# Bidirectional chunked delta-rule state layer with convolution, gating and output projection

A Trainium2 kernel in Tile, and a series of changes to it. Each change is traced through the code, then its result is given.

Phase 1 forms the projections with split high and low float32r parts, and `triangles` stores per-chunk triangular products to the DRAM tensors `S["at"]` and `S["lo"]`. Phase 2 walks 17 stages of eight chunks for each of two directions: `partL` loads operands, `partW`, `partU` and `partB` prepare the `g.E` matrices of the next stage, and `partS` carries the state through eight steps. All of these but `partL` are Python generators interleaved by token lists such as `ROUND`, so the traced order fixes which write a read sees, and `O.line` chains the TensorE instructions of phase 2 in that order. Phase 3 multiplies `S["mixT"]` by the output weights, adds the input and normalizes, and its first steps are slipped into the last stages of phase 2. Tiles with equal tags share `bufs` slots, and an earlier tile's accesses must end before the first write of a later tile that takes its slot.

## The inputs

The reference program's inputs, by name, type and shape:

~~~text
x_prompt: float32 [1, 128, 1024]
x_sample: float32 [1, 2048, 1024]
c: float32 [1, 1024]
state_wkv: float32 [1, 1, 2, 8, 64, 64]
c_ctx: float32 [1024]
w_ada: float32 [1, 1024, 3072]
b_ada: float32 [1, 3072]
norm_g: float32 [1, 1024]
w_in: float32 [1, 1024, 4096]
shift_mu: float32 [1, 3, 512]
decay_w0: float32 [1, 2, 512]
decay_down: float32 [1, 2, 1024, 64]
decay_up: float32 [1, 2, 64, 512]
iclr_bias: float32 [1, 2, 512]
iclr_down: float32 [1, 2, 1024, 64]
iclr_up: float32 [1, 2, 64, 512]
kk_scale: float32 [1, 512]
ka_scale: float32 [1, 512]
bonus_rk: float32 [1, 512]
gn_w: float32 [1, 512]
gn_b: float32 [1, 512]
conv_w: float32 [1, 3, 512]
w_out: float32 [1, 1024, 1024]
final_g: float32 [1024]
~~~

## The kernel

This version passes the check below. Parts that the changes do not touch are left out, as marked.

~~~python
import numpy as np
from contextlib import ExitStack
import concourse.bass as bass
from concourse import mybir
from concourse.masks import make_identity
F32 = mybir.dt.float32
F32R = mybir.dt.float32r
BF16 = mybir.dt.bfloat16
AF = mybir.ActivationFunctionType
ALU = mybir.AluOpType
PSUM = bass.MemoryType.PSUM
DRAM = bass.MemoryType.DRAM
NT = 2176
NCTX = 128
BLK = [(0, 384), (384, 384), (768, 384), (1152, 384), (1536, 384), (1920, 256)]
THIRD = [(0, 1), (2, 3), (4, 5)]
DEC = 0.6065306597126334
V_MU, V_W0, V_IB, V_KK, V_KA, V_RK, V_GW, V_GB, V_CW, V_NG, V_BSH, V_BSC, V_C, V_CC = (
    0, 12, 20, 28, 32, 36, 40, 44, 48, 60, 68, 76, 84, 92)
NV = 100
D_MU1, D_MUH, D_W0H, D_IBH, D_KA2, D_RKQ, D_GWH, D_GBH, D_CWH = 0, 12, 24, 32, 40, 44, 48, 52, 56
ND = 68
class Ctx:
    pass
def place(d, h):
    x = 1 - h if d == 0 else h
    return slice(x * 64, x * 64 + 64)
class Pool:
    def __init__(self, K, name, side, bufs=1, space=None):
        kw = dict(space=space) if space else {}
        self.cm = K.tc.tile_pool(name=name, bufs=bufs, side=side, reuse_waits="tile", **kw)
        self.tile = self.cm.__enter__().tile
    def close(self):
        self.cm.__exit__(None, None, None)
def phase1(K):
    nc, tc, A, S = K.nc, K.tc, K.A, K.S
    V, G, P, T = nc.vector, nc.gpsimd, nc.scalar, nc.tensor
# ... lines 38 to 44 left out
    pmm = Pool(K, "pmm", "left", 5, PSUM)
    pax = Pool(K, "pax", "right", 3, PSUM)
    idt = cp.tile([128, 128], F32, name="idt")
    make_identity(nc, idt)
    vec = cp.tile([128, NV], F32, name="vec")
    nc.sync.dma_start(vec[:], A["vec"])
    ones = tp.tile([128, 128], F32, tag="pv", name="ones", bufs=1)
    nc.sync.dma_start(ones[:], A["cst"][:, 0:128])
    onr = cp.tile([128, 128], F32R, name="onr")
    V.tensor_copy(onr[:], ones[:])
    onf = cp.tile([128, 128], F32R, name="onf")
    V.tensor_scalar(onf[:], ones[:], 0.0, 1.0, ALU.mult, ALU.add)
    smask = ca.tile([128, 384], BF16, name="smask")
    eps = cp.tile([128, 1], F32, name="eps")
    V.memset(eps[:], 1e-6)
    nln2 = cp.tile([128, 1], F32, name="nln2")
    V.memset(nln2[:], -0.6931471805599453)
    dv = cp.tile([128, ND], F32, name="dv")
    def ts(o, i, s1, s2=None, o0=ALU.mult, o1=ALU.add, eng=V):
        if s2 is None:
            eng.tensor_scalar(o, i, s1, None, o0)
        else:
            eng.tensor_scalar(o, i, s1, s2, o0, o1)
# ... lines 68 to 75 left out
    def vcol(i):
        return vec[:, i:i + 1]
    def dcol(i):
        return dv[:, i:i + 1]
    def load_up():
        raw = ta_.tile([128, 2, 2, 512], F32, tag="x", name="upraw", bufs=1)
        for h in range(2):
            nc.sync.dma_start(raw[h * 64:h * 64 + 64], A["wup"].rearrange("n (d p) c -> p n d c", d=2))
        parts = ca.tile([128, 8, 512], F32R, tag="upx", name="ups")
# ... lines 85 to 92 left out
    def load_w(cb):
        w = wp.tile([128, 2, 8, 128], F32R, tag="w", name=f"w{cb}_{K.u()}", bufs=4)
# ... lines 95 to 97 left out
        raw = wp.tile([128, 8, 128], F32, tag="wr", name=f"wr{cb}_{K.u()}", bufs=2)
# ... lines 99 to 103 left out
        return w
    def run(gen):
        for _ in gen:
            pass
    def make_h(j, x):
        t0, n = BLK[j]
        xt, rt = x
        hh = (hr if j in (0, 3) else hl).tile([128, 2, 8, 384], F32R, tag="h", name=f"h{j}")
# ... lines 112 to 123 left out
    def dense(w, hh, n, nm):
        ps = pmm.tile([128, 384], F32, tag="mm", name=f"mm{nm}_{K.u()}")
        products(ps, w, hh, n, range(8))
        return ps
    def products(ps, w, hh, n, ks):
        for k in ks:
            T.matmul(ps[:, :n], w[:, 0, k], hh[:, 0, k, :n], start=k == 0, stop=False)
            T.matmul(ps[:, :n], w[:, 0, k], hh[:, 1, k, :n], start=False, stop=False)
            K.dense = T.matmul(ps[:, :n], w[:, 1, k], hh[:, 0, k, :n], start=False, stop=k == 7).ins
    sc = cp.tile([128, 8, 2], F32, name="silu_c")
    th = tp.tile([128, 8, 2], F32, tag="silth", name="silth")
# ... lines 135 to 139 left out
    def load_x(j, pool=ta_, tag="x"):
        t0, n = BLK[j]
        xt = pool.tile([128, 8, 384], F32, tag=tag, name=f"x{j}")
        nc.sync.dma_start(xt[:, :, :n], A["xt"].rearrange("(k p) t -> p k t", p=128)[:, :, t0:t0 + n])
        return xt
    scp = cp.tile([128, 8, 32], F32, name="scp")
    G.memset(scp[:], 0.0)
    V.tensor_copy(scp[:, :, 0:2], sc[:])
    sel = cp.tile([128, 2], F32, name="sel")
    nc.sync.dma_start(sel[:], A["cst"][:, 512:514])
    def mod_rows(ps, wt, ks):
        for i, k in enumerate(ks):
            q = 32 * (k % 4)
            T.matmul(ps[q:q + 32, :], scp[:, k, :], wt[:, i, :], start=k < 4, stop=k >= 4)
    def parts_of(t_, n, nm, eng):
        hi = ta_.tile([128, 384], F32R, tag="hsh", name=f"hsh{nm}", bufs=1)
        lo = ta_.tile([128, 384], F32R, tag="vt", name=f"hsl{nm}", bufs=1)
        P.copy(hi[:, :n], t_[:, :n])
        eng.tensor_tensor(lo[:, :n], t_[:, :n], hi[:, :n].bitcast(F32), ALU.subtract)
        return hi, lo
    def part_sum(o, t_, n, nm, eng=G):
        hi, lo = parts_of(t_, n, nm, eng)
        ps = pax.tile([128, 384], F32, tag="ax", name=f"ps{nm}")
        T.matmul(ps[:, :n], o[:], hi[:, :n], start=True, stop=False)
        T.matmul(ps[:, :n], o[:], lo[:, :n], start=False, stop=True)
        return ps
    def norm(*a):
        run(norm_steps(*a))
        return xb[a[0]]
    def norm_steps(j, xt, eng=G):
        t0, n = BLK[j]
        acc = ta_.tile([128, 384], F32, tag="kk" if j == 1 else "nrm", name=f"ssq{j}", bufs=1)
        P.activation(acc[:, :n], xt[:, 0, :n], AF.Square)
        for k in range(1, 8):
            sq = ta_.tile([128, 384], F32, tag="t", name=f"sqx{j}_{k}", bufs=2)
# ... lines 175 to 184 left out
    hsl = [hr.tile([128, 8, 512], F32, tag="h", name="wadas0")]
    hsl += [hl.tile([128, 12, 512], F32, tag="h", name=f"wadas{i}") for i in range(1, 3)]
# ... lines 187 to 190 left out
    def first_products(ws, ks):
        n = BLK[0][1]
        if ks[0] == 0:
            psf.extend(pmm.tile([128, 384], F32, tag="mm", name=f"mmf{i}_{K.u()}") for i in range(len(ws)))
        for ps, w in zip(psf[-len(ws):], ws):
            products(ps, w, hs[0], n, ks)
    psm = {}
    for i, b in enumerate((0, 2, 1, 3)):
        pr = pmm.tile([128, 512], F32, tag="mm", name=f"psrow{b}")
# ... lines 200 to 210 left out
        rows = tp.tile([128, 512], F32, tag="pv", name=f"modrow{b}", bufs=1)
        V.tensor_copy(rows[:], pr[:])
        hf = b % 2
        if hf not in psm:
            psm[hf] = pax.tile([128, 8, 2], F32, tag="ax", name=f"psmod{hf}")
        for cb in range(4):
            T.matmul(psm[hf][:, b // 2 * 4 + cb, :], rows[:, cb * 128:(cb + 1) * 128], sel[:], start=True, stop=True)
        if b >= 2:
            gs = cp.tile([128, 4, 2], F32, name=f"gs{hf}")
            sh = cp.tile([128, 4, 2], F32, name=f"sh{hf}")
# ... lines 221 to 236 left out
    NRAW = 2
    rawl = [cp.tile([128, 6, 66], F32, name=f"rawl{i}") for i in range(NRAW)]
    rawc = [cp.tile([128, 130], F32, name=f"rawc{i}") for i in range(1)]
# ... lines 240 to 245 left out
    NPP = 1
    pp = [[ca.tile([128, 6, 65], F32, name=f"pp{d}_{i}") for i in range(NPP)] for d in range(2)]
# ... lines 248 to 250 left out
    carry = cp.tile([128, 2, 3, 64], F32, name="vcarry")
    cnt = dict(raw=0, rawc=0, pp=0)
    def rot(lst, key):
        i = cnt[key]
        cnt[key] = i + 1
        return lst[i % len(lst)]
    def lat_off(j):
        return 128 if j == 0 else 0
    def shifted(ps, j, mi, g, nm, bufs=2):
        t0, n = BLK[j]
        lo = lat_off(j)
        R = (n - lo) // 64
        rp = rot(rawl, "raw")
        P.copy(rp[:, :R, 1:65], ps[:, lo:n].rearrange("p (r c) -> p r c", c=64))
        q1 = tp.tile([128, 384], F32, tag="q1", name=f"q1{nm}_{K.u()}", bufs=2)
        P.activation(q1[:, :n], ps[:, :n], AF.Identity, scale=dcol(D_MU1 + mi * 4 + g))
        s = tp.tile([128, 384], F32, tag="sh", name=f"sh{nm}_{K.u()}", bufs=2)
        G.tensor_tensor(s[:, lo:n].rearrange("p (r c) -> p r c", c=64), rp[:, :R, 0:64], rp[:, :R, 2:66], ALU.add)
        if lo:
            rc = rot(rawc, "rawc")
            P.copy(rc[:, 1:129], ps[:, 0:128])
            V.tensor_tensor(s[:, 0:128], rc[:, 0:128], rc[:, 2:130], ALU.add)
        o = ta_.tile([128, 384], F32, tag="or" if nm == "v" else f"o{nm}", name=f"o{nm}_{K.u()}", bufs=bufs)
        V.scalar_tensor_tensor(o[:, :n], s[:, :n], dcol(D_MUH + mi * 4 + g), q1[:, :n], ALU.mult, ALU.add)
        return o
    def spill(name, g, j, t_, nm):
        t0, n = BLK[j]
        nc.sync.dma_start(S[name][g * 128:(g + 1) * 128, t0:t0 + n], t_[:, :n])
    pcsum = {}
    npair = [0, 0]
    spare = []
    def pair():
        npair[0] += 1
        nm = f"pair{npair[0]}"
        if late and npair[0] % 2:
            return wp.tile([128, 2, 384], F32, tag="wr", name=nm, bufs=2)
        return ta_.tile([128, 2, 384], F32, tag="sp", name=nm, bufs=2)
    def spill2(d, k, g, j, t_):
        t0, n = BLK[j]
        nc.sync.dma_start(S[f"ops{d}"][k:k + 2, g * 128:(g + 1) * 128, t0:t0 + n].rearrange("k p t -> p k t"), t_[:, :, :n])
    def staging(t_):
        npair[1] += 1
        if len(late) == 1:
            return wp.tile([128, 384], F32, tag="wr", name=f"stage{npair[1]}", bufs=2)
        if late:
            k = npair[1] % 8 * 384
            return spare[0][:, k:k + 384]
        return t_
    def triangles(g, j, todo):
        t0, n = BLK[j]
        nch, c0 = n // 64, t0 // 64
        ps = [pax.tile([128, 6, 64], F32, tag="ax", name=f"psA{g}_{j}_{x[0]}") for x in todo]
        for u in range(nch):
            us = slice(u * 64, u * 64 + 64)
            for h in range(2):
                r = slice(h * 64, h * 64 + 64)
                for p_, (d, al, be, _) in zip(ps, todo):
                    x, y = (be, al) if d == 0 else (al, be)
                    T.matmul(p_[place(d, h), u, :], x[r, us], y[r, us], start=True, stop=True)
        for p_, (d, _, _, t_) in zip(ps, todo):
            o = t_[:, :].rearrange("p (k u i) -> p k u i", k=2, i=32)
            P.copy(o[:, :, :nch], p_[:, :nch].rearrange("p u (k i) -> p k u i", k=2))
            for r in (slice(32, 64), slice(96, 128)):
                K.mark = P.copy(o[r, 0, :nch], p_[r, :nch, 32:64]).ins
            nc.sync.dma_start(S["at"][d, g, c0:c0 + nch].rearrange("u s b j i -> (s b j) u i"), o[:, 0, :nch])
            nc.sync.dma_start(S["lo"][d, g * 128:g * 128 + 128, c0:c0 + nch], o[:, 1, :nch])
    def mixA(g, j, ws, hh, lw, pre):
        t0, n = BLK[j]
        nch = n // 64
        c0, pc0 = t0 // 64, BLK[j - j % 2][0] // 64
        if j % 2 == 0:
            pcsum[g] = tp.tile([128, 2, 12], F32, tag="pcs", name=f"pcs{g}_{j}", bufs=2)
        pcs = pcsum[g]
        tl = lambda tag, b=1: (tp if tag == "sg" else ta_).tile([128, 384], F32, tag=tag, name=f"{tag}_{g}_{j}_{K.u()}", bufs=b)
        wk, wr_ = ws
        psk, psr = pre or (None, None)
        kS = shifted(psk or dense(wk, hh, n, "k"), j, 1, g, "k", 1)
        sq = tl("sq")
        P.activation(sq[:, :n], kS[:, :n], AF.Square, scale=vcol(V_KK + g))
# ... lines 330 to 336 left out
        V.tensor_tensor(kkn[:, :n], kk[:, :n], n2[:, :n], ALU.mult)
        rS = shifted(psr or dense(wr_, hh, n, "r"), j, 0, g, "r", 1)
        kds, todo = [], []
        for d in range(2):
            cs = slice(g * 128, g * 128 + 128)
            def lup(which):
                ps = pmm.tile([128, 384], F32, tag="mm", name=f"up{which}_{K.u()}")
                hi, lo = up[which, d]
                x = lw[which * 2 + d]
                T.matmul(ps[:, :n], hi[:, cs], x[:, :n], start=True, stop=False)
                T.matmul(ps[:, :n], lo[:, cs], x[:, :n], start=False, stop=True)
                return ps
            psw = lup(0)
# ... lines 350 to 358 left out
            c3 = c[:, :n].rearrange("p (a b) -> p a b", b=64)
            P.activation(pt[:, :nch, 1 - d:65 - d], c3, AF.Exp)
            P.activation(c[:, :n], c[:, :n], AF.Exp, bias=nln2[:], scale=-1.0)
            psa = lup(1)
# ... lines 363 to 394 left out
    def gateA(g, j, ws, hh, bsum):
        t0, n = BLK[j]
        nch = n // 64
        tl = lambda tag, b=1: (tp if tag == "sg" else ta_).tile([128, 384], F32, tag=tag, name=f"{tag}_{g}_{j}_{K.u()}", bufs=b)
        wv, wg = ws
        vS = shifted(dense(wv, hh, n, "v"), j, 2, g, "v", 1)
        psv = pax.tile([128, 3, 128], F32, tag="ax", name=f"psv{g}_{j}")
        for i in range(n // 128):
            T.transpose(psv[:, i, :], vS[:, i * 128:(i + 1) * 128], idt[:])
        vt = (wp if late else ta_).tile([128, 3, 128], F32, tag="wr" if late else "vt", name=f"vt{g}_{j}", bufs=2 if late else 1)
# ... lines 405 to 409 left out
        mn = ta_.tile([128, 3, 2], F32, tag="vmean", name=f"vmean{g}_{j}", bufs=1)
# ... lines 411 to 424 left out
    def convB(g, j, ws, hh):
        t0, n = BLK[j]
        lo = lat_off(j)
        R = (n - lo) // 64
# ... lines 429 to 431 left out
        ct = tp.tile([128, 384], F32, tag="q1", name=f"ct{g}_{j}", bufs=2)
# ... lines 433 to 435 left out
        def taps(o, prev, mid, nxt):
            ts(o, mid, cw[1])
            if prev is not None:
                V.scalar_tensor_tensor(o, prev, cw[0], o, ALU.mult, ALU.add)
            if nxt is not None:
                V.scalar_tensor_tensor(o, nxt, cw[2], o, ALU.mult, ALU.add)
        o = tp.tile([128, 7, 64], F32, tag="ob", name=f"ob{g}_{j}", bufs=2)
# ... lines 443 to 453 left out
        pv = tp.tile([128, 8, 64], F32, tag="pv", name=f"pv{g}_{j}", bufs=1)
# ... lines 455 to 471 left out
    def gateB(g, j, ws, hh, conv):
# ... lines 473 to 475 left out
        R = (n - lo) // 64
# ... lines 477 to 479 left out
        sg = tp.tile([128, 384], F32, tag="sg", name=f"sgb{g}_{j}", bufs=2)
# ... lines 481 to 483 left out
        bsv = tp.tile([128, 7, 64], F32, tag="pv", name=f"bsv{g}_{j}", bufs=1)
# ... lines 485 to 499 left out
    def gate_rows():
        for b in range(2):
            pr = pmm.tile([128, 512], F32, tag="mm", name=f"psgr{b}")
            for k2 in range(4):
                wt = wp.tile([128, 2, 512], F32, tag="wr", name=f"wgate{b}{k2}", bufs=2)
# ... lines 505 to 507 left out
            rows = tp.tile([128, 512], F32, tag="pv", name=f"gaterow{b}", bufs=1)
# ... lines 509 to 511 left out
            pg = pmm.tile([2, 512], F32, tag="mm", name=f"psgate{b}")
            T.matmul(pg[:], sel[:], rows[:], start=True, stop=True)
            gr = tp.tile([2, 512], F32, tag="pv", name=f"gate{b}", bufs=1)
# ... lines 515 to 518 left out
    def lora_down(j, wd, wi, pre):
        n = BLK[j][1]
        nm = j % 2
        lw = [ta_.tile([128, 384], F32R, tag=f"lw{i}_{nm}", name=f"lw{i}_{j}") for i in range(4)]
        for which, (w, fn) in enumerate(((wd, AF.Tanh), (wi, AF.Copy))):
            ps = pre[which] if pre else dense(w, hs[j], n, f"l{which}")
            f = tp.tile([128, 384], F32, tag="q1", name=f"lf{which}_{j}", bufs=2)
# ... lines 526 to 532 left out
    def coming(j, j2):
        yield from norm_steps(j, load_x(j))
        yield from make_h(j, xb[j])
        yield from norm_steps(j2, load_x(j2))
    for t3, js in enumerate(THIRD):
# ... lines 538 to 542 left out
        WA, WB = ((4, 0), (8, 12)), ((20, 24), (28, 16))
        early = gate_rows() if t3 == 0 else iter(())
        def prepare(j):
            if j not in hs:
                if t3 == 0:
                    pre[0] = psf[2:]
                    mraw = ta_.tile([128, 384], F32, tag="t", name="smaskraw", bufs=2)
                    nc.sync.dma_start(mraw[:], A["cst"][:, 128:512])
                    V.tensor_copy(smask[:], mraw[:])
                run(make_h(j, xb[j]))
            lws[j] = lora_down(j, wd, wi, psf[:2] if j == 0 else None)
# ... lines 554 to 580 left out
        def partB(g, j, h, wb):
            if h == 0:
                conv[g, j] = convB(g, j, wb, hs[j])
            else:
                gateB(g, j, wb, hs[j], conv.pop((g, j)))
# ... lines 586 to 589 left out
        if t3 == 2:
            spare.append(ta_.tile([128, 3072], F32, tag="x", name="stages", bufs=1))
            early = K.ahead1(hr.tile([128, 6144], F32, tag="h", name="inv"))
        for g in range(4):
            turn(0, g, (g, 0) if t3 < 2 else {1: (0, 0), 3: (0, 1)}.get(g))
            turn(1, g, (g, 1) if t3 < 2 else None)
        run(more)
        run(early)
        if t3 == 2:
            for p in (pax, ta_, hr, ca):
                p.close()
            early = K.early()
            for g in (1, 2, 3):
                for h in range(2):
                    wb = [load_w(cb + g) for cb in WB[h]]
                    for j in js:
                        partB(g, j, h, wb)
                        next(early, None)
        for _ in early:
            pass
    for p in (pmm, tp, hl, wp, cp):
        p.close()
def layout(I):
# ... lines 613 to 632 left out
    cst[:, 128:512] = (np.arange(384) % 64 != 0).astype(np.float32)
    return dict(x=x, xt=xt, win=win, wup=wup, wada=wada, vec=vec, cst=cst)
SCR = {}
for _d in range(2):
    SCR[f"ops{_d}"] = (4, 512, NT)
SCR.update(pc=(512, 2, 34), vt=(4, 64, 34, 128), sg=(512, NT), q=(512, NT), mixT=(1024, NT))
NST = 17
LA = 3
ROUND = "f b L L u U S b S b U S b S b B L L T S B S B S B S B".split()
ROUND_END = "f b L L u U S b S b U S b b S B L L T S B S B S B S B B".split()
ROUND_LAST = "S b S b S b S b".split()
def phase2(K):
    nc, tc, A, S = K.nc, K.tc, K.A, K.S
    V, G, P, T = nc.vector, nc.gpsimd, nc.scalar, nc.tensor
    D = nc.sync.dma_start
    B = Ctx()
    O = Ctx()
    O.line = False
    O.n = 0
    O.scaled = O.last = O.solved = None
    H = (slice(0, 64), slice(64, 128))
    def setup_first():
        O.r0 = Pool(K, "p2r0", "right")
        O.rI = Pool(K, "p2rI", "right")
        O.fg = Pool(K, "p2fg", "right")
        O.pm = Pool(K, "p2m", "right", 2, PSUM)
        O.p2 = None
        one = O.r0.tile([128, 706], F32, name="consts")
        D(one[:], A["one"])
        B.mF = one[:, 0:256].rearrange("p (i t) -> p i t", t=128)
        B.mE, B.mG = [one[:, k:k + 128].rearrange("p (i t) -> p i t", t=64) for k in (256, 384)]
        B.I2, B.idt, B.hm = one[:, 512:576], one[:, 576:704], one[:, 704:706]
        B.ops, B.low = {}, {}
        stage_place(O.r0, 0)
        B.hold = [O.r0.tile([128, 2, 8, 64], F32, tag=f"o2{d}", name=f"o2{d}", bufs=1) for d in range(2)]
        B.fg = [O.fg.tile([128, 2, 3, 2, 8, 64], F32, name=f"fg{d}") for d in range(2)]
# ... lines 669 to 672 left out
        B.zb = O.r0.tile([128, 2, 8, 64], F32, tag="zb", name="zb", bufs=1)
    def stage_place(pool, i):
        B.ops[i] = [pool.tile([128, 2, 8, 64], F32, tag=f"o{i}{d}", name=f"o{i}{d}", bufs=1) for d in range(2)]
        B.low[i] = pool.tile([128, 2, 8, 32], F32, tag=f"a{i}", name=f"a{i}", bufs=1)
    def spare(name, dt, tag):
        pool = O.rI if tag == "ab" else O.l1 if tag[:2] in ("ab", "o1", "o3") else O.r0
        return pool.tile([128, 1024], dt, tag=tag, name=name, bufs=1)
    def setup_rest():
        D = P.dma_start
        O.l0 = Pool(K, "p2l0", "left")
        O.l1 = Pool(K, "p2l1", "left")
        O.p2 = Pool(K, "p2s", "left", 3, PSUM)
        O.pS = Pool(K, "p2S", "left", 3, PSUM)
        cp = O.l0
        vec = cp.tile([128, 4], F32, name="vec2")
        D(vec[:], A["vec"][:, V_GW:V_GW + 4])
        B.gwh = cp.tile([128, 4], F32, name="gwh")
        V.tensor_scalar(B.gwh[:], vec[:], 0.5, None, ALU.mult)
        B.geps = cp.tile([128, 1], F32, name="geps")
        V.memset(B.geps[:], 64e-5)
        B.pc = cp.tile([64, 2, 8, 34], F32, name="pc")
        for d in range(2):
            D(B.pc[:, d], S["pc"][:, d].rearrange("(e c) n -> c e n", c=64))
        for i in (1, 3):
            stage_place(O.l1, i)
        B.ops[2] = B.hold
        B.low[2] = O.l1.tile([128, 2, 8, 32], F32, tag="a2", name="a2", bufs=1)
    def ps_tile(shape, name):
        O.n += 1
        if O.pm is not None and (O.n % 5 < 2 or O.p2 is None):
            return O.pm.tile(shape, F32, tag="m", name=name)
        return O.p2.tile(shape, F32, tag="s", name=name)
    def copy(dst, src, negate=False):
        if negate:
            P.activation(dst, src, AF.Copy, scale=-1.0)
        else:
            P.copy(dst, src)
    def behind(r, ins):
        if ins is not None:
            tc.add_manual_dep(r.ins, ins.name, mybir.DependencyInfo(mybir.DependencyClass.NoSync, mybir.DependencyReason.DATA), reason="order")
    def mm(*a, **k):
        r = T.matmul(*a, start=True, stop=True, **k)
        K.first = r.ins
        if O.line:
            behind(r, O.last)
            O.last = r.ins
    def tr(*a):
        r = T.transpose(*a)
        if O.line:
            behind(r, O.last)
            O.last = r.ins
    def tl(shape, tag, b, pool=None, dt=F32):
        return (pool or O.l0).tile(shape, dt, tag=tag, name=f"{tag}_{K.u()}", bufs=b)
# ... lines 726 to 730 left out
    def half(g, n):
        h = n if g.d == 0 else 1 - n
        return slice(h * 4, h * 4 + 4)
    def partL(s, after=None):
        st = Ctx()
        st.g = []
        st.low = B.low[s % (LA + 1)]
        for gi, (d, units, blk) in enumerate(stages[s]):
            g = Ctx()
            st.g.append(g)
            g.d, g.units, g.blk = d, units, blk
            g.ops = B.ops[s % (LA + 1)][d]
            src = S[f"ops{d}"][0:4:3]
            if blk is None:
                for k in range(2):
                    D(g.ops[:, k].rearrange("p (g u) t -> p g (u t)", u=2), src[k, :, 0:128].rearrange("(g p) t -> p g t", p=128))
            else:
                p, c0 = units[0]
                D(g.ops[:].rearrange("p k u t -> p k (u t)"), src[:, p * 128:(p + 1) * 128, c0 * 64:(c0 + 8) * 64].rearrange("k p t -> p k t"))
        for gi, g in enumerate(st.g):
            src = S["lo"][g.d]
            if g.blk is None:
                D(st.low[:, gi].rearrange("r (p u) i -> r p (u i)", u=2), src[:, 0:2].rearrange("(p r) u i -> r p (u i)", r=128))
            else:
                p, c0 = g.units[0]
                behind(D(st.low[:, gi], src[p * 128:p * 128 + 128, c0:c0 + 8]), after)
        return st
    def partI(s, after=None):
        if s < 6:
            ab = B.hold[s % 2][:].rearrange("p k u t -> p (k u t)").rearrange("p (j i) -> p j i", i=32)
        else:
            ab = tl([128, 32, 32], "ab2" if s % 2 else "ab", 1, O.l1 if s % 2 else O.rI)
        load_I(s, ab, after or O.scaled)
        solve(s, ab, tl([128, 16, 32], "zt", 2, O.rI), tl([128, 512], "ztmp", 1, O.rI), tl([128, 16], "dgp", 1, O.rI), O.solved)
    def ahead1(x):
# ... lines 766 to 769 left out
        for k in range(2):
            load_I(k, ab[k], K.mark)
        yield
        for k in range(2):
            for _ in range(2):
                yield
            solve(k, ab[k], zt[k], x[:, 5120:5632], x[:, 5632:5648], K.mark)
            yield
    def load_I(s, ab, after):
        for gi, (d, units, blk) in enumerate(stages[s]):
            for h in range(2):
                dst = ab[h * 64 + gi * 32:h * 64 + gi * 32 + 32].rearrange("p j i -> p (j i)")
                if blk is None:
                    src = S["at"][d, :, 0:2].rearrange("p u s b j i -> p (u s b) (j i)")
                else:
                    src = S["at"][d, units[0][0], units[0][1]:units[0][1] + 8].rearrange("u s b j i -> (u s b) (j i)")
                behind(D(dst, src), after)
    def solve(*a):
        for _ in solve_steps(G, *a):
            pass
# ... lines 790 to 811 left out
    def by_vector(s, d):
        x = [B.fg[d][:, k, 2].rearrange("p h u t -> p (h u t)") for k in range(2)]
        ab = x[0].rearrange("p (j i) -> p j i", i=32)
        load_I(s, ab, K.dense)
        yield
        yield from solve_steps(V, s, ab, x[1][:, 0:512].rearrange("p (a b) -> p a b", b=32), x[1][:, 512:1024],
                               O.rI.tile([128, 16], F32, tag="dgv", name=f"dgv{s}", bufs=1), K.dense)
    def first_states(g, D):
        for u, (p, c) in enumerate(g.units):
            if g.blk is None and c == g.d:
                G.memset(g.sv[0:64, u], 0.0)
            elif g.blk is not None and c == (2 if g.d == 0 else 33):
                D(g.sv[0:64, u], S["sti"][:, g.d, 2 * p:2 * p + 2, :])
    def center_states():
        x = O.rI.tile([64, 16, 64], F32, tag="ab", name="st0", bufs=1)
        D(x[:], A["st0"].rearrange("k d h v -> k (d h) v"))
        mn = O.rI.tile([64, 16], F32, tag="dgp", name="st0mean", bufs=1)
        V.tensor_reduce(mn[:], x[:], mybir.AxisListType.X, ALU.add)
        V.tensor_scalar(mn[:], mn[:], -1.0 / 64, None, ALU.mult)
        V.tensor_tensor(x[:], x[:], mn[:].unsqueeze(2).broadcast_to((64, 16, 64)), ALU.add)
        D(S["sti"].rearrange("k d h v -> k (d h) v"), x[:])
    def load_v(dst, units, D):
        p, c0 = units[0]
        if p == units[-1][0]:
            D(dst.rearrange("t u h v -> t u (h v)"), S["vt"][p, :, c0:c0 + 8])
        else:
            D(dst.rearrange("t (g u) h v -> t g (u h v)", u=2), S["vt"][:, :, 0:2].rearrange("g t u c -> t g (u c)"))
    def load_half(g, us, D):
        p, c0 = g.units[us.start]
        src = S[f"ops{g.d}"][1:3]
# ... lines 842 to 848 left out
    def states(s, st):
        D = nc.sync.dma_start if s else P.dma_start
        for g in st.g:
            g.sv = tl([128, 8, 2, 64], "sv", 4)
            load_v(g.sv[64:128], g.units, D)
            first_states(g, D)
    def partW(s, st):
        D = nc.sync.dma_start if s else P.dma_start
# ... lines 857 to 870 left out
            def product(k, x, nm):
                ps = [ps_tile([128, 4, 128], f"ps{nm}{s}_{gi}_{n}") for gi in range(2)]
                for i in range(4):
                    for gi, g in enumerate(st.g):
                        u = half(g, n).start + i
                        for h in range(2):
                            mm(ps[gi][place(g.d, h), i, :].rearrange("p (b t) -> p b t", b=2), g.ops[H[h], k, u, :], B.fg[g.d][H[h], x, g.io, h, u])
                return ps
# ... lines 879 to 891 left out
    def partU(s, st):
# ... lines 893 to 901 left out
        for r0, r1 in rows:
            copy(zr[r1], pu[r1])
        yield
        pw = ps_tile([128, 16, 32], f"psW{s}")
# ... lines 906 to 911 left out
        for r0, r1 in rows:
            copy(zf[r0, :, 32:64], pw[r0], True)
        yield
    ynew = {}
    held = {}
    pend = []
    def partB(s, st):
        for n in range(2):
            px = [ps_tile([128, 4, 128], f"psX{s}_{gi}_{n}") for gi in range(2)]
            for i in range(4):
                for gi, g in enumerate(st.g):
                    u = half(g, n).start + i
                    for h in range(2):
                        r = place(g.d, h)
                        mm(px[gi][H[1 - h], i, :], B.zb[r, gi, u, :], g.F[n][r, i, :])
            for gi, g in enumerate(st.g):
                for h in range(2):
                    copy(g.fs[H[1 - h], g.io, h, half(g, n)], px[gi][H[1 - h]].rearrange("p u (b t) -> p b u t", b=2), True)
            yield
            for h2 in range(2):
                for gi, g in enumerate(st.g):
                    if h2 == 0:
                        g.E.append(tl([128, 4, 2, 128], "E", 4))
                    us = half(g, n)
                    k = (h2 if g.d == 0 else 1 - h2) * 2
                    lt, rt = (g.fs, g.gs) if g.d == 0 else (g.gs, g.fs)
                    pe = ps_tile([128, 2, 2, 128], f"psE{s}_{gi}_{n}{h2}")
                    for i in range(2):
                        u = us.start + k + i
                        for hd in range(2):
                            for x in range(2):
                                mm(pe[H[x], i, hd, :].rearrange("p (b t) -> p b t", b=2), lt[:, x * g.op, hd, u], rt[:, g.io, hd, u])
                    to = lambda c: g.E[n][:, k:k + 2, :, c].rearrange("p a b c -> p (a b) c")
                    of = lambda c: pe[:].rearrange("p a b c -> p (a b) c")[:, :, c]
                    V.tensor_tensor(to(H[1]), of(H[1]), B.mE[:, g.d].unsqueeze(1).broadcast_to((128, 4, 64)), ALU.mult)
                    copy(to(H[0]), of(H[0]))
                    yield
    def partS(s, st, nxt):
        sp = {}
        for i in range(8):
            for gi, g in enumerate(st.g):
                d = g.d
                ctx = g.blk is None
                u = i % 4 * 2 + i // 4 if ctx else i
                u = u if d == 0 else 7 - u
                p, c = g.units[u]
                lastc = c == ((1 if d == 0 else 0) if ctx else (33 if d == 0 else 2))
                sv = g.sv
                n, k = (u // 4 if d == 0 else 1 - u // 4), u % 4
                m, q = (u % 2, u // 2) if ctx else (u // 4, u % 4)
                if i == 0 and not ctx and gi in held:
                    G.tensor_copy(sv[0:64, u], held.pop(gi)[:])
                if i % 4 == 0:
                    sp[gi] = O.pS.tile([128, 4, 2, 64], F32, tag="S", name=f"psS{s}_{gi}_{i}")
                for hd in range(2):
                    for x in H:
                        mm(sp[gi][x, q, hd, :], g.E[n][:, k, hd, x], sv[:, u, hd, :])
                if not (lastc and not ctx):
                    if ctx and lastc:
                        so = tl([64, 2, 64], "so", 2)
                        dst = so[:]
                    elif (not ctx) and i == 7:
                        if nxt.g[gi].blk is None:
                            held[gi] = tl([64, 2, 64], "held", 2)
                            dst = held[gi][:]
                        else:
                            dst = nxt.g[gi].sv[0:64, 0 if d == 0 else 7]
                    else:
                        dst = sv[0:64, u + (1 if d == 0 else -1)]
                    r = V.tensor_tensor(dst, sp[gi][0:64, q], B.pc[0:64, d, 2 * p:2 * p + 2, c:c + 1].broadcast_to((64, 2, 64)), ALU.mult)
                    O.scaled = r.ins
                    if ctx and lastc:
                        D(S["nst"][:, d, 2 * p:2 * p + 2, :], so[:])
                if i % 4 == 3:
                    outputs(g.units[0][0], g.blk, m, sp[gi])
            yield
    def outputs(p, blk, m, ps):
        y, there = ynew.setdefault((p, blk), (None, []))
        if y is None:
            y = tl([128, 4, 128], "y", 5)
            ynew[p, blk] = y, there
        r = slice(m * 64, m * 64 + 64)
        src = ps[64:128].rearrange("p q h v -> p q (h v)")
        if m in there:
# ... lines 996 to 1002 left out
    def finish(p, blk, y):
# ... lines 1004 to 1009 left out
        def fetch(nm, t_):
            if blk is None:
                D(t_[:].rearrange("p (g t) -> p g t", t=128), S[nm][:, 0:128].rearrange("(g p) t -> p g t", p=128))
            else:
                D(t_[:], S[nm][p * 128:(p + 1) * 128, t0:t0 + 512])
# ... lines 1015 to 1044 left out
        V.tensor_tensor(o[:], o[:], q[:], ALU.add)
        if blk is None:
            D(S["mixT"][0:512, 0:128].rearrange("(g p) t -> p g t", p=128), o[:].rearrange("p (g t) -> p g t", t=128))
        else:
            D(S["mixT"][p * 128:(p + 1) * 128, t0:t0 + 512], o[:])
        K.mixed[blk] = K.mixed.get(blk, 0) + 1
        yield
    sts = {}
    K.mixed = {}
    def early():
# ... lines 1055 to 1058 left out
        vec = (x for k in range(2) for x in by_vector(3 + k, k))
        next(vec)
        yield
        sts[0] = partL(0, K.dense)
        next(vec)
        yield
        W, uu, bb = partW(0, sts[0]), partU(0, sts[0]), partB(0, sts[0])
        for gen in (W, W, uu, uu, uu):
            next(gen, None)
            next(vec, None)
            next(vec, None)
            yield
        partI(5, B.back)
        for gen in (bb, W, W):
            next(gen, None)
            next(vec, None)
            yield
        for _ in vec:
            pass
        B.bb = bb
    def main():
        setup_rest()
        run = lambda gen: [None for _ in gen]
        states(0, sts[0])
        sts[1] = partL(1)
        bb = B.bb
        O.line = True
        next(bb)
        sts[2] = partL(2, K.first)
        partI(6, K.first)
        for _ in range(3):
            next(bb)
        sts[LA] = partL(LA, K.first)
        partI(7, O.solved)
        tail = iter(())
        for s in range(NST):
            st = sts.pop(s)
            more = s + 1 < NST
            nil = iter(())
            W, uu = (partW(s + 1, sts[s + 1]), partU(s + 1, sts[s + 1])) if more else (nil, nil)
            own, bb = bb, partB(s + 1, sts[s + 1]) if more else nil
            todo = [pend.pop(0) for _ in range(len(pend) if s > NST - 4 else min(1, len(pend)))]
            if s == NST - 3:
                O.pm.close()
                O.pm = None
                K.weights()
                tail = K.ahead()
            gens = dict(L=W, b=own, u=uu, U=uu, B=bb, S=partS(s, st, sts.get(s + 1)))
            def play(tokens):
                for c in tokens:
                    if c == "f":
                        for f in todo:
                            for _ in range(3):
                                next(f, None)
                    elif c == "T":
                        for f in todo:
                            run(f)
                    else:
                        next(gens[c])
                        if c == "S":
                            next(tail, None)
            if more:
                play(ROUND if s < NST - 2 else ROUND_END)
            else:
                play(ROUND_LAST)
                O.line = False
                O.fg.close()
                run(tail)
                tail = K.tail()
                for f in todo:
                    run(f)
                play("S" * 4)
            if s + LA + 1 < NST:
                sts[s + LA + 1] = partL(s + LA + 1)
            if 1 <= s and s + 7 < NST:
                partI(s + 7)
        for f in pend:
            for _ in f:
                pass
        for p in (O.pS, O.p2):
            p.close()
        K.rest(tail)
        for p in (O.l1, O.l0, O.rI, O.r0):
            p.close()
    K.early, K.main, K.spare, K.ahead1 = early, main, spare, ahead1
def layout2(I):
# ... lines 1145 to 1156 left out
    for k in range(2):
        hm[np.arange(128) // 32 % 2 == k, k] = 1
    return dict(st0=st0, one=np.concatenate([m[:, :2].reshape(128, 256), m[:, 2:, 64:].reshape(128, 256), i2, np.eye(128, dtype=np.float32), hm], 1))
SCR2 = dict(at=(2, 4, 34, 2, 2, 32, 32), lo=(2, 512, 34, 32), zt=(NST, 2, 16, 2, 2, 16, 32), nst=(64, 2, 8, 64), sti=(64, 2, 8, 64))
def phase3(K):
    nc, tc, A, S = K.nc, K.tc, K.A, K.S
    V, G, P, T = nc.vector, nc.gpsimd, nc.scalar, nc.tensor
    D = nc.sync.dma_start
    O = Ctx()
    wk = {}
    CONV, ATT = (4, 5, 6, 7), (0, 1, 2, 3)
    TILES = [5, 6, 7, 8, 9, 10, 11, 12, 0, 13, 14, 15, 16, 1, 2, 3, 4]
    AHEAD = TILES[:2]
    z0 = {}
    def load_raw(k):
        raw = O.r.tile([128, 1024], F32, tag="raw", name=f"woraw{k}", bufs=2)
        D(raw[:], A["wout"][k * 128:(k + 1) * 128, :])
        return raw
    def load_k(k, hi, lo, eng, raw=None):
        copy = P.copy if raw is None else G.tensor_copy
        raw = raw or load_raw(k)
        copy(hi[:], raw[:])
        eng.tensor_tensor(lo[:], raw[:], hi[:].bitcast(F32), ALU.subtract)
        wk[k] = (hi, lo)
    def load_m(pool, i, ks, b, copy=P.copy, eng=V):
        t0 = i * 128
        a = "c" if ks is CONV else "a"
        mx = O.r.tile([128, 4, 128], F32, tag="raw", name=f"mx{a}{i}", bufs=2)
        D(mx[:], S["mixT"].rearrange("(k p) t -> p k t", p=128)[:, ks[0]:ks[0] + 4, t0:t0 + 128])
        mh = pool.tile([128, 4, 128], F32R, tag=f"mh{a}", name=f"mh{a}{i}", bufs=b)
        ml = pool.tile([128, 4, 128], F32R, tag=f"ml{a}", name=f"ml{a}{i}", bufs=b)
# ... lines 1188 to 1190 left out
    def products(ps, ms, cs, ks, start, stop):
        mh, ml = ms
        for n, k in enumerate(ks):
            hi, lo = wk[k]
            T.matmul(ps[:], mh[:, n], hi[:, cs], start=start and n == 0, stop=False)
            T.matmul(ps[:], mh[:, n], lo[:, cs], start=False, stop=False)
            T.matmul(ps[:], ml[:, n], hi[:, cs], start=False, stop=stop and n == 3)
    HALF = [slice(0, 512), slice(512, 1024)]
    def weights():
        O.r = Pool(K, "p3r", "left")
        O.pr = Pool(K, "p3pr", "right", 2, PSUM)
        O.pu = O.pr
        O.raw = [load_raw(k) for k in CONV[:2]]
    def ahead():
        yield
        for n, k in enumerate(CONV):
            load_k(k, *[K.spare(f"wo{a}{k}", F32R, f"o{k - 3}{m}") if n < 2 else O.r.tile([128, 1024], F32R, name=f"wo{a}{k}") for m, a in enumerate("hl")], G, O.raw[n])
            if n < 2:
                O.raw.append(load_raw(CONV[n + 2]))
            yield
        for i in AHEAD:
            ms = load_m(O.r, i, CONV, 1, G.tensor_copy, G)
            if i not in z0:
                z0[i] = K.spare(f"z0_{i}", F32, "ab2" if z0 else "ab")
            for h in range(2):
                ps = O.pr.tile([128, 512], F32, tag="u", name=f"psa{i}_{h}")
                products(ps, ms, HALF[h], CONV, True, True)
                P.copy(z0[i][:, HALF[h]], ps[:])
                yield
    def tail():
        O.l = Pool(K, "p3l", "right")
        for k in ATT:
            load_k(k, *[K.spare(f"wo{a}{k}", F32R, ("o00", "o01", "o30", "o31", "zb")[k * 2 + n]) if k * 2 + n < 5 else O.l.tile([128, 1024], F32R, name=f"wo{a}{k}") for n, a in enumerate("hl")], G)
        gb = O.l.tile([128, 2, 1024], F32, name="gb")
        for s in range(2):
            D(gb[:, s], S["gate"][s:s + 1, :].broadcast_to((128, 1024)))
        fg = O.l.tile([128, 1024], F32, name="fg")
        D(fg[:], A["fg"].broadcast_to((128, 1024)))
        eps = O.l.tile([128, 1], F32, name="eps3")
        V.memset(eps[:], 1e-6)
        yield
        def tl(shape, tag, i, dt=F32, b=2):
            return O.l.tile(shape, dt, tag=tag, name=f"{tag}{i}", bufs=b)
        for i in TILES:
            t0 = i * 128
            mc = load_m(O.r, i, CONV, 1) if i not in z0 else None
            assert K.mixed[(i - 1) // 4 if i else None] == (4 if i else 1)
            ma = load_m(O.l, i, ATT, 2)
            xt = tl([128, 1024], "x3", i)
            D(xt[:], A["x"][t0:t0 + 128, :])
            z = tl([128, 1024], "z", i)
            s = 1 if i == 0 else 0
            ss = tl([128, 2], "ss", i)
            sq = tl([128, 512], "sq", i, b=1)
            last = i == TILES[-1]
            for n, cs in enumerate(HALF):
                ps = O.pu.tile([128, 512], F32, tag="u", name=f"psu{i}_{cs.start}")
                if mc:
                    products(ps, mc, cs, CONV, True, False)
                products(ps, ma, cs, ATT, not mc, True)
                if mc:
                    V.tensor_tensor(z[:, cs], ps[:], gb[:, s, cs], ALU.mult)
                else:
                    V.tensor_tensor(z[:, cs], ps[:], z0[i][:, cs], ALU.add)
                    V.tensor_tensor(z[:, cs], z[:, cs], gb[:, s, cs], ALU.mult)
                (V if last else G).tensor_tensor(z[:, cs], z[:, cs], xt[:, cs], ALU.add)
                P.activation(sq[:], z[:, cs], AF.Square, accum_out=ss[:, n:n + 1])
            V.tensor_tensor(ss[:, 0:1], ss[:, 0:1], ss[:, 1:2], ALU.add)
            P.activation(ss[:, 0:1], ss[:, 0:1], AF.Sqrt, bias=eps[:], scale=1.0 / 1024)
            V.reciprocal(ss[:, 0:1], ss[:, 0:1])
            for cs in HALF if last else [slice(0, 1024)]:
                V.scalar_tensor_tensor(z[:, cs], z[:, cs], ss[:, 0:1], fg[:, cs], ALU.mult, ALU.mult)
                D(S["y"][t0:t0 + 128, cs], z[:, cs])
            yield
    def rest(gen):
        O.pl = Pool(K, "p3pl", "left", 6, PSUM)
        O.pu = O.pl
        for _ in gen:
            pass
        for p in (O.pl, O.pr, O.l, O.r):
            p.close()
    K.weights, K.ahead, K.tail, K.rest = weights, ahead, tail, rest
def layout3(I):
    f = lambda n: np.asarray(I[n], np.float32)
    return dict(wout=np.ascontiguousarray(f("w_out")[0]), bgate=np.ascontiguousarray(f("b_ada")[:, 2048:]),
                fg=np.ascontiguousarray(f("final_g")[None]))
def build(nc, tc, A, outs):
    K = Ctx()
    K.nc, K.tc, K.A = nc, tc, A
    n = [0]
    def u():
        n[0] += 1
        return n[0]
# ... lines 1284 to 1293 left out
def kernel(**inputs):
# ... lines 1295 to 1297 left out
    L = {**layout(inputs), **layout2(inputs), **layout3(inputs)}
    nc = _bacc.Bacc("TRN2", target_bir_lowering=False, num_devices=1)
    arrays = {f"in_{k}": v for k, v in L.items()}
    A = {k: nc.dram_tensor(f"in_{k}", v.shape, F32, kind="ExternalInput").ap() for k, v in L.items()}
    outs = {"y": nc.dram_tensor("out_y", (NT, 1024), F32, kind="ExternalOutput").ap(),
            "nst": nc.dram_tensor("out_nst", (64, 2, 8, 64), F32, kind="ExternalOutput").ap()}
# ... lines 1304 to 1309 left out
~~~

## The check

Each version is built for the chip and then run in the instruction-level simulator with its race detector on. The run must end, and the outputs must be finite and agree with the reference within bounds. A version can fail by a data race (a PSUM bank conflict among them), a semaphore race, a deadlock, NaN or inf, wrong values, a read of memory that it has not written, or a refusal by the build. The simulator fills memory that was never written with NaN and refuses most reads of bytes that still belong to an earlier tile. Tile gives a tile its slot at its first write; tiles of one tag take their slots in the order in which the code first writes them, while other ready work may be reordered; a deadlock over slots is found when the kernel is built.

## Change 1, to the kernel above

~~~diff
--- before.py
+++ after.py
@@ -22,8 +22,8 @@
 ND = 68
 class Ctx:
     pass
-def place(d, h):
-    x = 1 - h if d == 0 else h
+def place(d, h, c=0):
+    x = (1 - h if d == 0 else h) ^ (c & 1)
     return slice(x * 64, x * 64 + 64)
 class Pool:
     def __init__(self, K, name, side, bufs=1, space=None):
@@ -299,21 +299,33 @@
     def triangles(g, j, todo):
         t0, n = BLK[j]
         nch, c0 = n // 64, t0 // 64
-        ps = [pax.tile([128, 6, 64], F32, tag="ax", name=f"psA{g}_{j}_{x[0]}") for x in todo]
+        split = 3 - len(todo)
+        m = nch // split
+        ps = [[pax.tile([128, 6 // split, 64], F32, tag="ax", name=f"psA{g}_{j}_{x[0]}_{k}") for k in range(split)] for x in todo]
         for u in range(nch):
             us = slice(u * 64, u * 64 + 64)
+            k = u % split
             for h in range(2):
                 r = slice(h * 64, h * 64 + 64)
                 for p_, (d, al, be, _) in zip(ps, todo):
                     x, y = (be, al) if d == 0 else (al, be)
-                    T.matmul(p_[place(d, h), u, :], x[r, us], y[r, us], start=True, stop=True)
+                    T.matmul(p_[k][place(d, h ^ k), u // split, :], x[r, us], y[r, us], start=True, stop=True)
         for p_, (d, _, _, t_) in zip(ps, todo):
             o = t_[:, :].rearrange("p (k u i) -> p k u i", k=2, i=32)
-            P.copy(o[:, :, :nch], p_[:, :nch].rearrange("p u (k i) -> p k u i", k=2))
-            for r in (slice(32, 64), slice(96, 128)):
-                K.mark = P.copy(o[r, 0, :nch], p_[r, :nch, 32:64]).ins
-            nc.sync.dma_start(S["at"][d, g, c0:c0 + nch].rearrange("u s b j i -> (s b j) u i"), o[:, 0, :nch])
-            nc.sync.dma_start(S["lo"][d, g * 128:g * 128 + 128, c0:c0 + nch], o[:, 1, :nch])
+            at, low = S["at"][d, g, c0:c0 + nch], S["lo"][d, g * 128:g * 128 + 128, c0:c0 + nch]
+            for k in range(split):
+                q = slice(k, nch, split)
+                P.copy(o[:, :, q], p_[k][:, :m].rearrange("p u (k i) -> p k u i", k=2))
+                for r in (slice(32, 64), slice(96, 128)):
+                    K.mark = P.copy(o[r, 0, q], p_[k][r, :m, 32:64]).ins
+                if k == 0:
+                    nc.sync.dma_start(at[q].rearrange("u s b j i -> (s b j) u i"), o[:, 0, q])
+                    nc.sync.dma_start(low[:, q], o[:, 1, q])
+                else:
+                    for x in range(2):
+                        rx, ry = slice(x * 64, x * 64 + 64), slice(64 - x * 64, 128 - x * 64)
+                        nc.sync.dma_start(at[q, x].rearrange("u b j i -> (b j) u i"), o[ry, 0, q])
+                        nc.sync.dma_start(low[rx, q], o[ry, 1, q])
     def mixA(g, j, ws, hh, lw, pre):
         t0, n = BLK[j]
         nch = n // 64
@@ -638,9 +650,8 @@
 SCR.update(pc=(512, 2, 34), vt=(4, 64, 34, 128), sg=(512, NT), q=(512, NT), mixT=(1024, NT))
 NST = 17
 LA = 3
-ROUND = "f b L L u U S b S b U S b S b B L L T S B S B S B S B".split()
-ROUND_END = "f b L L u U S b S b U S b b S B L L T S B S B S B S B B".split()
-ROUND_LAST = "S b S b S b S b".split()
+ROUND = "f b L L S u b S b S S U S T U S L S B S L B B".split()
+ROUND_END = "f b L L u S b S b S U S T U S L L S B S B B S".split()
 def phase2(K):
     nc, tc, A, S = K.nc, K.tc, K.A, K.S
     V, G, P, T = nc.vector, nc.gpsimd, nc.scalar, nc.tensor
@@ -945,7 +956,7 @@
                     of = lambda c: pe[:].rearrange("p a b c -> p (a b) c")[:, :, c]
                     V.tensor_tensor(to(H[1]), of(H[1]), B.mE[:, g.d].unsqueeze(1).broadcast_to((128, 4, 64)), ALU.mult)
                     copy(to(H[0]), of(H[0]))
-                    yield
+                yield
     def partS(s, st, nxt):
         sp = {}
         for i in range(8):
@@ -1086,8 +1097,7 @@
         next(bb)
         sts[2] = partL(2, K.first)
         partI(6, K.first)
-        for _ in range(3):
-            next(bb)
+        next(bb)
         sts[LA] = partL(LA, K.first)
         partI(7, O.solved)
         tail = iter(())
@@ -1103,31 +1113,27 @@
                 O.pm = None
                 K.weights()
                 tail = K.ahead()
-            gens = dict(L=W, b=own, u=uu, U=uu, B=bb, S=partS(s, st, sts.get(s + 1)))
-            def play(tokens):
-                for c in tokens:
-                    if c == "f":
-                        for f in todo:
-                            for _ in range(3):
-                                next(f, None)
-                    elif c == "T":
-                        for f in todo:
-                            run(f)
-                    else:
-                        next(gens[c])
-                        if c == "S":
-                            next(tail, None)
-            if more:
-                play(ROUND if s < NST - 2 else ROUND_END)
-            else:
-                play(ROUND_LAST)
+            if s == NST - 1:
+                run(own)
                 O.line = False
                 O.fg.close()
                 run(tail)
                 tail = K.tail()
                 for f in todo:
                     run(f)
-                play("S" * 4)
+            gens = dict(L=W, b=own, u=uu, U=uu, B=bb, S=partS(s, st, sts.get(s + 1)))
+            for c in (ROUND if s < NST - 2 else ROUND_END if more else "S" * 8):
+                if c == "f":
+                    for f in todo:
+                        for _ in range(3):
+                            next(f, None)
+                elif c == "T":
+                    for f in todo:
+                        run(f)
+                else:
+                    next(gens[c])
+                    if c == "S":
+                        next(tail, None)
             if s + LA + 1 < NST:
                 sts[s + LA + 1] = partL(s + LA + 1)
             if 1 <= s and s + 7 < NST:
~~~

The change splits the `triangles` PSUM tile by chunk parity when `todo` has one entry, makes `partB` yield once per `h2`, and rewrites the round token lists and the last stage's order. Two things are to be checked: whether the half-swapping DMAs put every odd chunk where `load_I` and `partL` read it, and whether the new token order has `partB` write each `g.E` slice before `partS` reads it.

`split = 3 - len(todo)` is 2 for one entry, so chunk `u` goes to tile `u % 2`, slot `u // 2`. `nch` is 6 or 4, so `m` is 3 or 2. For `k == 1`, `place(d, h ^ k)` names the half opposite to `place(d, h)`, and `P.copy` keeps partitions, so `o` holds odd chunks with halves exchanged. The DMA loop reads `o[ry, ...]`, with `ry` starting at `64 - x * 64`, into `at[q, x]` and `low[rx, q]`. The second exchange undoes the first, so `load_I` and `partL` find one layout for all chunks. Two `ax` tiles are open for either length of `todo`, against three slots.

`partB` now yields three times per `n`, six in all. Each list has three `B`, and stage 0 gets one step in `early` and two `next(bb)`, so every stage starts with `E[0]` complete. In both lists the first, second and third `S` follow four, five and six steps. A block stage reads `E[1]` from `i == 4`, a context stage from `i == 2`, the third `S`. The last stage calls `run(own)` before its eight `S`. New `E` tiles are first written at the second `B`, after the last read of the old `E[0]`, so the four `E` slots suffice.

Verdict: it passes the check.

Result: the version passed the check.

## Change 2, to the kernel above

~~~diff
--- before.py
+++ after.py
@@ -639,7 +639,7 @@
 NST = 17
 LA = 3
 ROUND = "f b L L u U S b S b U S b S b B L L T S B S B S B S B".split()
-ROUND_END = "f b L L u U S b S b U S b b S B L L T S B S B S B S B B".split()
+ROUND_END = ROUND + ["B"]
 ROUND_LAST = "S b S b S b S b".split()
 def phase2(K):
     nc, tc, A, S = K.nc, K.tc, K.A, K.S
~~~

The change defines `ROUND_END` as `ROUND` with one more `B`, which moves the fifth `b` from before the fourth `S` to after it. Two things are to be checked: whether every slice of `g.E` that the fourth step of `partS` reads in stage `NST - 2` is written by then, and whether the `B` tokens leave `partB` exactly the steps that `ROUND_LAST` plays.

`ROUND` has four `b` before its fourth `S`. Five `B` of the stage before have already run, so nine of the ten steps of `partB` are traced there. Steps six to ten are the `n == 1` copy, `h2 == 0` for groups 0 and 1, then `h2 == 1` for groups 0 and 1. The tenth, which writes the `h2 == 1` slice of `g.E[1]` for group 1, comes after that `S`.

Stage 15 is the context stage. The directions start at chunks 2 and 33, so the last pair finishes blocks 1 and 2 in its third stage and 0 and 3 in its fourth; `TILES` puts tile 0 between them, and `held` carries states across. At `i == 3`, `u = i % 4 * 2 + i // 4` is 6, or 1 after `7 - u`, so `n` is 1 and `k` is 2 or 1: the unwritten slice.

The list has six `B` and `ROUND_LAST` four `b`, ten together, so the second place holds. At the first, the state matmul reads bytes of a reused `E` slot that still belong to an earlier `E` tile.

Verdict: it reads memory that it has not written, or goes out of bounds.

Result: the version read memory that it had not written, or went out of bounds.

~~~text
RuntimeError: Attempt to read data for sbuf tensor E_1238_18450 (id: 1506) accessed memory that's potentially conflicting with
  - E_1214_17920 (line 725, 
~~~

## Change 3, on top of change 1

~~~diff
--- before.py
+++ after.py
@@ -22,8 +22,8 @@
 ND = 68
 class Ctx:
     pass
-def place(d, h, c=0):
-    x = (1 - h if d == 0 else h) ^ (c & 1)
+def place(d, h):
+    x = 1 - h if d == 0 else h
     return slice(x * 64, x * 64 + 64)
 class Pool:
     def __init__(self, K, name, side, bufs=1, space=None):
@@ -299,33 +299,21 @@
     def triangles(g, j, todo):
         t0, n = BLK[j]
         nch, c0 = n // 64, t0 // 64
-        split = 3 - len(todo)
-        m = nch // split
-        ps = [[pax.tile([128, 6 // split, 64], F32, tag="ax", name=f"psA{g}_{j}_{x[0]}_{k}") for k in range(split)] for x in todo]
+        ps = [pax.tile([128, 6, 64], F32, tag="ax", name=f"psA{g}_{j}_{x[0]}") for x in todo]
         for u in range(nch):
             us = slice(u * 64, u * 64 + 64)
-            k = u % split
             for h in range(2):
                 r = slice(h * 64, h * 64 + 64)
                 for p_, (d, al, be, _) in zip(ps, todo):
                     x, y = (be, al) if d == 0 else (al, be)
-                    T.matmul(p_[k][place(d, h ^ k), u // split, :], x[r, us], y[r, us], start=True, stop=True)
+                    T.matmul(p_[place(d, h), u, :], x[r, us], y[r, us], start=True, stop=True)
         for p_, (d, _, _, t_) in zip(ps, todo):
             o = t_[:, :].rearrange("p (k u i) -> p k u i", k=2, i=32)
-            at, low = S["at"][d, g, c0:c0 + nch], S["lo"][d, g * 128:g * 128 + 128, c0:c0 + nch]
-            for k in range(split):
-                q = slice(k, nch, split)
-                P.copy(o[:, :, q], p_[k][:, :m].rearrange("p u (k i) -> p k u i", k=2))
-                for r in (slice(32, 64), slice(96, 128)):
-                    K.mark = P.copy(o[r, 0, q], p_[k][r, :m, 32:64]).ins
-                if k == 0:
-                    nc.sync.dma_start(at[q].rearrange("u s b j i -> (s b j) u i"), o[:, 0, q])
-                    nc.sync.dma_start(low[:, q], o[:, 1, q])
-                else:
-                    for x in range(2):
-                        rx, ry = slice(x * 64, x * 64 + 64), slice(64 - x * 64, 128 - x * 64)
-                        nc.sync.dma_start(at[q, x].rearrange("u b j i -> (b j) u i"), o[ry, 0, q])
-                        nc.sync.dma_start(low[rx, q], o[ry, 1, q])
+            P.copy(o[:, :, :nch], p_[:, :nch].rearrange("p u (k i) -> p k u i", k=2))
+            for r in (slice(32, 64), slice(96, 128)):
+                K.mark = P.copy(o[r, 0, :nch], p_[r, :nch, 32:64]).ins
+            nc.sync.dma_start(S["at"][d, g, c0:c0 + nch].rearrange("u s b j i -> (s b j) u i"), o[:, 0, :nch])
+            nc.sync.dma_start(S["lo"][d, g * 128:g * 128 + 128, c0:c0 + nch], o[:, 1, :nch])
     def mixA(g, j, ws, hh, lw, pre):
         t0, n = BLK[j]
         nch = n // 64
~~~

The change returns `triangles` to one PSUM tile per entry of `todo`, with two DMAs each, and drops the third parameter of `place`, keeping the new round order. Two things are to be checked: whether `S["at"]` and `S["lo"]` hold each chunk in the halves that `load_I` and `partL` expect, and whether the `ax` tiles alive at once fit the three slots of `pax`.

`p_[place(d, h), u, :]` puts half `h` of every chunk in half `1 - h` for `d == 0` and in half `h` for `d == 1`, whatever the parity of `u`. The three `P.copy` keep partitions. One DMA then writes `"u s b j i -> (s b j) u i"`, so `s` is the partition half, and the other writes all 128 rows of `S["lo"]` unpermuted. `load_I` reads `"u s b j i -> (u s b) (j i)"` and `partL` reads `src[p * 128:p * 128 + 128, c0:c0 + 8]`, both without parity. The exchange of odd chunks and the DMAs that undid it leave together, so every chunk stands where it is read.

`ps` holds one tile per entry. The version it starts from took `u % split` with `split = 3 - len(todo)` and filled tiles for lengths 1 and 2 of a list built over two `d`. A tile takes 6 * 64 * 4 = 1536 bytes, inside a 2 KiB bank. From the first matmul to the last `P.copy` the function writes no other `ax` tile, so at most two are held against three slots.

Verdict: it passes the check.

Result: the version passed the check.

## Change 4, to the kernel above

~~~diff
--- before.py
+++ after.py
@@ -699,7 +699,7 @@
         B.low[2] = O.l1.tile([128, 2, 8, 32], F32, tag="a2", name="a2", bufs=1)
     def ps_tile(shape, name):
         O.n += 1
-        if O.pm is not None and (O.n % 5 < 2 or O.p2 is None):
+        if O.pm is not None and (O.n % 4 == 0 or O.p2 is None):
             return O.pm.tile(shape, F32, tag="m", name=name)
         return O.p2.tile(shape, F32, tag="s", name=name)
     def copy(dst, src, negate=False):
@@ -716,6 +716,11 @@
         if O.line:
             behind(r, O.last)
             O.last = r.ins
+    def pin(r):
+        behind(r, O.last)
+        O.last = r.ins
+    def now(r):
+        behind(r, O.last)
     def tr(*a):
         r = T.transpose(*a)
         if O.line:
~~~

The change makes `ps_tile` take every fourth tile, instead of two in five, from `O.pm` once `O.p2` exists, and defines helpers `pin` and `now`. Two things are to be checked: whether the tiles `product` and `partB` hold open together fit the slots of `O.pm` and `O.p2` under the `O.line` order, and whether the instruction order is unaffected by the two helpers.

`product` opens two tiles, `px` opens two, and each `pe` is read by `V.tensor_tensor` and `copy` before the next is made. `O.pm` has two slots and `O.p2` three. Two stretches bound what is open. In `early`, `O.p2` is `None`, so `partW(0, sts[0])`, `partU(0, sts[0])` and a step of `partB` live in the two slots of `O.pm`. From stage `NST - 3`, `O.pm` is `None` and `ROUND` runs in the three slots of `O.p2`. The diff leaves both branches as they are.

In between, every fourth tile goes to `O.pm`, so neighbouring tiles take two slots of `O.p2` or one of each pool, within three and two, and a slot of `O.p2` comes round after four tiles, later than in the last stages. `O.line` chains `mm` and `tr` in traced order, and a tile's readers are traced before the tile that needs its slot. No matmul waits on a copy that depends on a later matmul.

`pin` and `now` are new names, and the diff adds no call of them. The code they join ran without them, so `behind` gets the same edges from `mm` and `tr`.

Verdict: it passes the check.

Result: the version passed the check.

## Change 5, to the kernel above

~~~diff
--- before.py
+++ after.py
@@ -734,12 +734,12 @@
     def partL(s, after=None):
         st = Ctx()
         st.g = []
-        st.low = B.low[s % (LA + 1)]
+        st.low = B.low[s % LA]
         for gi, (d, units, blk) in enumerate(stages[s]):
             g = Ctx()
             st.g.append(g)
             g.d, g.units, g.blk = d, units, blk
-            g.ops = B.ops[s % (LA + 1)][d]
+            g.ops = B.ops[s % LA][d]
             src = S[f"ops{d}"][0:4:3]
             if blk is None:
                 for k in range(2):
~~~

The change makes `partL` rotate `B.ops` and `B.low` over `LA` buffers, three, instead of `LA + 1`. Two things are to be checked: whether every read of a stage's `g.ops` and `st.low` is issued before `partL` refills that buffer three stages on, and whether the last readers of `B.ops[1]` and `B.ops[2]` precede the first writes of the tiles `K.spare` takes under their tags in `ahead`.

`partL(s + LA + 1)` is traced at the end of pass `s` and refills buffer `(s + 4) % 3`, that of stage `s + 1`. Pass `s` plays four `L` and three `u` or `U` of that stage, and its `partW` and `partU` are never advanced later. `partB` and `partS` read `B.zb`, `g.F`, `g.fs`, `g.gs`, `g.E`, `g.sv` and `B.pc` instead. `partL(LA, K.first)` refills buffer 0 after `early` has stepped `partW(0, ...)` four times and `partU(0, ...)` three times. Each refill follows its reads, and three buffers hold stages `s + 2` to `s + 4`.

`ahead` takes tags `o10` and `o11` at the second `S` of pass 14 and `o20` and `o21` at the third. `B.ops[2]` last serves stage 14, read in pass 13. `B.ops[1]` serves stage 16, read by `partW` in pass 15, after the copy into `o10` is traced. That copy gets the slot only when the earlier tile's accesses are done, so it waits while other work proceeds. `partW` of stage 16 needs nothing of `ahead`: its PSUM tiles come from `O.p2`, and phase 3's `T.matmul` calls stay outside the `O.line` chain. No circle closes.

Verdict: it passes the check.

Result: the version passed the check.
